# A change to a kernel

A Trainium2 kernel in Tile. Each change is traced through the code before it is run; then its result is given, and at the end why.

## The inputs

From the reference program:

~~~python
D_MODEL = 1024
BATCH = 1
SEQ = 512
DEPTH = 2
N_EVEN = (DEPTH + 1) // 2
N_ODD = DEPTH // 2
NORM_EPS = 1e-6
RG_WIDTH = D_MODEL
RG_HEADS = 8
RG_HEAD_DIM = RG_WIDTH // RG_HEADS
RG_CONV = 4
RG_C = 8.0
RG_CONV_LEFT = 2
SC_WIDTH = D_MODEL
SC_CONV = 3
SC_CONV_LEFT = 1
EVEN_IN = 2 * RG_WIDTH + 4 * SC_WIDTH
EVEN_MIX = RG_WIDTH + SC_WIDTH
GLA_HEADS = 4
GLA_KEY = D_MODEL // 2
GLA_VAL = D_MODEL
GLA_DK = GLA_KEY // GLA_HEADS
GLA_DV = GLA_VAL // GLA_HEADS
GLA_RANK = 16
GLA_NORMALIZER = 16.0
GLA_CHUNK = 64
ODD_IN = 2 * GLA_KEY + 2 * GLA_VAL + 2 * GLA_RANK
N_A_LAYERS = DEPTH // 2
N_B_LAYERS = DEPTH - N_A_LAYERS
HEAD_DIM = 64
SB_HEADS = D_MODEL // HEAD_DIM
NSA_HEADS = D_MODEL // HEAD_DIM
NSA_KV_HEADS = 4
NSA_GROUP = NSA_HEADS // NSA_KV_HEADS
N_BRANCHES = 3
ROPE_DIMS = HEAD_DIM // 4
ROPE_THETA = 500000.0
D_FF = -(-8 * D_MODEL // (3 * 256)) * 256
Q_BLOCK = 128
SEL_Q_BLOCK = 64
CMP_BLOCK = 32
CMP_STRIDE = 16
CMP_HIDDEN = 4 * HEAD_DIM
SEL_BLOCK = 64
def setup_inputs(seed=0):
    out = dict(first_inputs(seed))
    for name, value in second_inputs(seed + 1).items():
        if name != "x":
            out[name + "_2"] = value
    return out
def setup_inputs(seed=0):
    import zlib
    import numpy as np
    out = dict(_drawn_inputs(seed))
    spreads = {}
    factors = {'rg_gate_b': 8.0,
     'ffn1_norm_2': 8.0,
     'mix_norm_2': 6.218,
     'ffn2_norm_2': 8.0,
     'kv_norm_2': 8.0,
     'nsa_k_norm_2': 8.0,
     'cmp_pos_k_2': 8.0,
     'cmp_pos_v_2': 36.208,
     'nsa_q_norm_2': 8.0}
    for name, (base, spread) in spreads.items():
        noise = np.random.default_rng([zlib.crc32(name.encode()), seed]).standard_normal(out[name].shape)
        drawn = base * np.exp(spread * noise) if base else spread * noise
        out[name] = __import__('jax').numpy.asarray(drawn.astype(out[name].dtype))
    for name, factor in factors.items():
        out[name] = (out[name] * factor).astype(out[name].dtype)
    return out
~~~

## The kernel

This version passes the check below. Parts that the changes do not touch are left out, as marked.

~~~python
from contextlib import ExitStack, nullcontext
import numpy as np
import concourse.bass as bass
import concourse.tile as tile
from concourse import mybir
F32 = mybir.dt.float32
F32R = mybir.dt.float32r
AF = mybir.ActivationFunctionType
OP = mybir.AluOpType
AX = mybir.AxisListType
PSUM = bass.MemoryType.PSUM
T = 512
# ... lines 13 to 49 left out
class Kernel:
    def __init__(self, tc, A, start=None, stop=None):
        self.tc, self.nc, self.A, self.start, self.stop = tc, tc.nc, A, start, stop
    def tmp(self, w=512, dt=F32, name="tmp"):
        return self.tp.tile([128, w], dt, tag="tmp" if dt == F32 else "tmpr", name=name)
    def wload(self, src, n=2048, eng=None, high=True):
        nc = self.nc
        ws = self.sb.tile([128, n], F32, tag="ws", name="ws")
        wh = self.sb.tile([128, n], F32R, tag="wh", name="wh")
        wl = self.sb.tile([128, n], F32R, tag="wl", name="wl")
        with self.tc.high_priority() if high else nullcontext():
            nc.sync.dma_start(ws, src)
            for a in range(0, n, 1024):
                b = min(a + 1024, n)
                nc.scalar.activation(wh[:, a:b], ws[:, a:b], AF.Copy)
                (eng or nc.vector).tensor_tensor(wl[:, a:b], ws[:, a:b], wh[:, a:b].bitcast(F32), OP.subtract)
        return wh, wl
# ... lines 67 to 71 left out
    def hilo(self, src, hi, lo):
        self.nc.scalar.activation(hi, src, AF.Copy)
        self.nc.vector.tensor_tensor(lo, src, hi.bitcast(F32), OP.subtract)
    def hilo_new(self, src):
        t = [self.tmp(dt=F32R) for _ in range(2)]
        self.hilo(src, *t)
        return t
    def proj(self, w, x, width=256, nk=8, ms=None, mid=None):
        wh, wl = w
# ... lines 81 to 90 left out
        wh, wl = w
# ... lines 92 to 99 left out
    def sq_acc(self, N, src, m, s=FULL):
        nc = self.nc
        if m == 0:
            if s.start in (None, 0):
                N["acc"] = self.sb.tile([128, T], F32, tag="acc", name="acc")
            nc.scalar.activation(N["acc"][:, s], src, AF.Square)
        else:
            q = self.sb.tile([128, T], F32, tag="sq", name="sq")
            nc.scalar.activation(q[:, s], src, AF.Square)
# ... lines 109 to 119 left out
    def root(self, ps, y, t):
# ... lines 121 to 123 left out
        nc.scalar.activation(t, y, AF.Square)
        nc.vector.scalar_tensor_tensor(t, ps, 1024 * EPS, t, op0=OP.add, op1=OP.mult)
        nc.scalar.activation(y, y, AF.Copy, scale=-1.0 / 2048)
# ... lines 127 to 132 left out
        nc.vector.tensor_scalar(t, t, -0.5, 1.5, op0=OP.mult, op1=OP.add)
    def r_tok(self, R):
        nc = self.nc
        ps = self.pss.tile([128, 4, 128], F32, tag="ss", name="rt")
        for j in range(4):
            nc.tensor.transpose(ps[:, j, :], R[:, 128 * j:128 * j + 128], self.ident)
        r = self.cc["rtok"]
        nc.vector.tensor_copy(r, ps[:, :, 0])
        return r
    def xg_new(self):
        return (self.sb.tile([128, 8, T], F32R, tag="xh", name="xh"),
                self.sb.tile([128, 8, T], F32R, tag="xl", name="xl"))
    def xg(self, xg, m, g, s=FULL):
        nc = self.nc
        gc = self.prm[:, COL[g] + m:COL[g] + m + 1]
        nc.scalar.activation(xg[0][:, m, s], self.h[m][:, s], AF.Copy, scale=gc)
        nc.vector.scalar_tensor_tensor(xg[1][:, m, s], self.h[m][:, s], gc, xg[0][:, m, s].bitcast(F32),
                                       op0=OP.mult, op1=OP.subtract)
    def finish(self, m, g, s=FULL):
        if g is None:
            self.nc.sync.dma_start(self.A["out"][:, m, s], self.h[m][:, s])
            return
        if m == 0 and s.start in (None, 0):
            self.xn, self.N = self.xg_new(), {}
        self.xg(self.xn, m, g, s)
        self.sq_acc(self.N, self.h[m][:, s], m, s)
    def post(self, R, x, tag, g, nxt, s, ms=range(8)):
        nc = self.nc
        R, hp = R[:, :256], R[:, 256:]
        for m in ms:
            gc = self.prm[:, COL[g] + m:COL[g] + m + 1]
            t = self.tp.tile([128, 256], F32, tag=tag, name="xs")
            nc.sync.dma_start(t, x[:, m, s])
            h = self.h[m][:, s]
            pool = m % 2 == 0 and s == HALVES[0]
            y = h if pool else hp
            nc.vector.scalar_tensor_tensor(y, h, gc, R, op0=OP.mult, op1=OP.mult)
            (nc.gpsimd if pool else nc.vector).tensor_tensor(h, t, y, OP.add)
            self.finish(m, nxt, s)
    def out_post(self, lhs, Y, x, tags, g, nxt, ptags):
        nc = self.nc
        A, B = HALVES
        Rp = self.pj.tile([128, T], F32, tag=ptags[2], name="Rp")
        sums = [self.pj.tile([128, T], F32, tag=t, name="ss")[:, A] for t in (ptags[0], ptags[1])]
        roots = [self.sb.tile([128, T], F32, tag=t, name="root") for t in ("R", "acc")]
        sq = {}
        def out(m, s):
            ps = self.pj.tile([128, T], F32, tag="pj", name="y")
# ... lines 181 to 190 stand in the diff
            nc.tensor.matmul(sums[i], self.ones, sq.pop(m), start=start, stop=stop)
        def factor(i, R):
            y, t = (roots[i][:, s] for s in HALVES)
            nc.vector.scalar_tensor_tensor(R[:, A], t, -3072.0, y, op0=OP.add, op1=OP.mult)
            return R
        for m in range(8):
            out(m, A)
            if m in (3, 5, 7):
                total(0, m - 2, m == 3)
        a6, a7 = sq[6], sq[7]
        out(0, B)
        nc.tensor.matmul(sums[0], self.ones, a6, start=False, stop=False)
        out(1, B)
        nc.tensor.matmul(sums[0], self.ones, a7, start=False, stop=True)
        self.root(sums[0], roots[0][:, A], roots[0][:, B])
        R = factor(0, Rp)
        for m in range(2, 8):
            out(m, B)
            total(1, m - 2, m == 2)
            self.post(R, x, tags[1], g, nxt, A, range(max(m - 3, 0), m - 2) if m < 7 else range(4, 8))
        with self.tc.high_priority():
            total(1, 6)
            total(1, 7, stop=True)
            self.root(sums[1], roots[1][:, A], roots[1][:, B])
        def tail(tag, ptag):
            with self.tc.high_priority():
                R = factor(1, self.pj.tile([128, T], F32, tag=ptag, name="Rp"))
            self.post(R, x, tag, g, nxt, B)
        self.halves = tail
    def out_part(self, m, w, Y, first):
        wh, wl = w
        ps = self.pj.tile([128, T], F32, tag="pj", name="y")
        for k in range(4):
            c = slice(k * 512 + m % 4 * 128, k * 512 + m % 4 * 128 + 128)
            self.mm3(ps, (wh[:, c], wl[:, c]), Y[k], k == 0, k == 3)
        if first:
            self.nc.scalar.activation(self.h[m], ps, AF.Copy)
        else:
            self.nc.vector.tensor_tensor(self.h[m], ps, self.h[m], OP.add)
    def begin(self, ws, x, tag="pj", xs=None, extra=None):
        tags = [tag] * len(ws) if isinstance(tag, str) else tag
        out = [[self.pj.tile([128, T], F32, tag=t, name="pj") for _ in range(2)] for t in tags]
        ws = list(ws)
        halves = bool(self.halves)
        def product(n, k, s):
            wh, wl = ws[n]
            for m in range(2):
# ... lines 238 to 240 left out
        for n in range(len(ws)):
            for k in range(8):
# ... lines 243 to 247 left out
                if k == 4 and n + 1 < len(ws) and callable(ws[n + 1]):
                    ws[n + 1] = ws[n + 1]()
# ... lines 250 to 252 left out
        if halves:
            for k in range(8):
                for n in range(len(ws)):
# ... lines 256 to 262 left out
    def run(self):
        tc, nc, A = self.tc, self.nc, self.A
        with ExitStack() as stack:
            sb0 = stack.enter_context(tc.tile_pool(name="sb", bufs=1))
            self.dr = stack.enter_context(tc.tile_pool(name="dr", bufs=1, space=bass.MemoryType.DRAM))
            self.stack_ = stack
            self.sb = Bufs(sb0, {"ws": 2, "wh": 2, "wl": 2, "sq": 1, "acc": 2, "R": 1,
# ... lines 270 to 273 left out
            with tc.high_priority():
                ws, wh, wl = (self.sb.tile([128, 2048], dt, tag=t, name=t) for t, dt in (("ws", F32), ("wh", F32R), ("wl", F32R)))
                for m in range(8):
                    if m % 2 == 0:
                        nc.sync.dma_start(ws[:, 256 * m:256 * m + 512], A["ev_in"][0][:, 256 * m:256 * m + 512])
# ... lines 279 to 294 left out
            def first(m):
                s = slice(256 * m, 256 * m + 512)
                nc.scalar.activation(wh[:, s], ws[:, s], AF.Copy)
                nc.vector.tensor_tensor(wl[:, s], ws[:, s], wh[:, s].bitcast(F32), OP.subtract)
                for n in (m, m + 1):
                    self.finish(n, parts[a][2])
            self.w0 = wh, wl, first
# ... lines 302 to 311 left out
    def even(self):
        tc, nc, A, prm = self.tc, self.nc, self.A, self.prm
        POOL = (1, 5)
        self.log_exp()
        wh, wl, parts = self.w0
# ... lines 317 to 321 left out
        with tc.tile_pool(name="ev", bufs=1, reuse_waits="tile") as p0, tc.tile_pool(name="evp", bufs=1, space=PSUM, reuse_waits="tile") as pp:
            p = self.tp = Bufs(p0, {"tmp": 2, "tmpr": 2, "yh": 6, "yl": 6, "pad": 2, "sz": 3, "et": 12, "t4": 1, "th": 2,
# ... lines 324 to 370 left out
            def recurrence(i):
                G = groups[i]
                gh, gl = (p.tile([128, 1024], F32R, tag=t, name=t) for t in ("gh", "gl"))
                ws = self.sb.tile([128, 2048], F32, tag="ws", name="gs")[:, :1024]
                nc.sync.dma_start(ws, A["ev_gate"][i])
                nc.scalar.activation(gh, ws, AF.Copy)
                (nc.gpsimd if i else nc.vector).tensor_tensor(gl, ws, gh.bitcast(F32), OP.subtract)
                t4 = p.tile([128, 4, T], F32, tag="t4", name="t4")
                todo = []
                def second(m, d, t, th, a):
                    nc.vector.scalar_tensor_tensor(th, a, 1.0, th, op0=OP.add, op1=OP.mult)
                    nc.vector.tensor_scalar(a, th, -1.0, 1.0, op0=OP.mult, op1=OP.add)
                    nc.vector.scalar_tensor_tensor(t4[:, 2 * m + d, :], th, 2.0, th, op0=OP.subtract, op1=OP.mult)
# ... lines 384 to 418 left out
                for m in range(2):
# ... lines 420 to 422 left out
                    self.hilo(h, *G["Y"][m])
                    yield
            def first(i, m, ps):
# ... lines 426 to 431 left out
                self.hilo(ua, *ur)
# ... lines 433 to 444 left out
            def dense(i):
                G = groups[i]
                def products(n, w=None, ready=()):
                    w = w or self.wload(A["ev_in"][6 * i + n], eng=nc.gpsimd if n in POOL else None)
                    for m in range(2):
                        yield m, (ready[m] if m < len(ready) else self.proj(w, x, ms=[m])[0])
                def out(n):
                    w = self.wload(A["ev_out"][i - 1, n], eng=nc.gpsimd)
                    for m in range(4):
                        self.out_part(4 * n + m, w, groups[i - 1]["Y"], i == 1)
                        if m % 2:
                            yield
                if i:
                    for m, ps in products(0):
                        first(i, m, ps)
                        yield
                    w, ready = None, ()
                else:
                    pa = start()
                    w = self.wload(A["ev_in"][1], high=False)
                    ready = self.proj(w, x, ms=[0], mid=lambda: self.rstd(N))
                    for m in range(2):
                        first(i, m, pa[m])
                        if m == 0:
                            constants()
                        yield
                for m, ps in products(1, w, ready):
                    G["sz"].append(silu2(ps))
                    yield
                bs, vs = [], []
                for m, ps in products(2):
                    xb = et()
                    scaled(ps, xb)
                    bs.append(xb)
                    yield
                if i:
                    yield from out(0)
                for m, ps in products(3):
                    pad = padded(1, 3)
                    nc.vector.tensor_tensor(bs[m], bs[m], N["R"], OP.mult)
                    nc.vector.tensor_tensor(pad[:, 1:1 + T], ps, bs[m], OP.mult)
                    v = bs[m]
                    conv(pad, 3, "sc_w", 2 * i + m, None, v)
                    vs.append(v)
                    yield
                if i in (1, 2):
                    yield from out(1)
                for m, ps in products(4):
                    nc.vector.tensor_tensor(vs[m], vs[m], N["R"], OP.mult)
                    nc.vector.tensor_tensor(vs[m], ps, vs[m], OP.mult)
                    yield
                for m, ps in products(5):
                    sz = silu2(ps)
                    nc.vector.scalar_tensor_tensor(vs[m], vs[m], 0.5, sz, op0=OP.mult, op1=OP.mult)
                    G["Y"][2 + m] = [p.tile([128, T], F32R, tag=t, name=t) for t in (("yh", "yl") if i < 3 else ("uar", "uar"))]
                    self.hilo(vs[m], *G["Y"][2 + m])
                    yield
                if i == 3:
                    yield from out(1)
            groups = [{"ua": [], "ur": [], "sz": [], "Y": [None] * 4} for _ in range(4)]
# ... lines 505 to 511 stand in the diff
                            if next(r, 1):
                                steps.remove(r)
            for r in steps:
                for _ in r:
                    pass
            ws = self.sb.tile([128, 2048], F32, tag="ws", name="ws")
            nc.sync.dma_start(ws, A["ev_out"][3, 0])
            oh = p.tile([128, 4, T], F32R, tag="t4", name="oh").rearrange("p a b -> p (a b)")
            nc.scalar.activation(oh, ws, AF.Copy)
            W = []
            for k, t in enumerate(("gh", "gl")):
                c = slice(1024 * k, 1024 * k + 1024)
                ol = p.tile([128, 1024], F32R, tag=t, name="ol")
                nc.gpsimd.tensor_tensor(ol, ws[:, c], oh[:, c].bitcast(F32), OP.subtract)
                W.append((oh[:, c], ol))
            wh, wl = self.wload(A["ev_out"][3, 1])
            W += [(wh[:, :1024], wl[:, :1024]), (wh[:, 1024:], wl[:, 1024:])]
            self.w0 = self.wload(A["od_qk"][0])
            self.log_exp()
            self.out_post(lambda k, m: [t[:, 128 * m:128 * m + 128] for t in W[k]], groups[3]["Y"], A["x"], ("et", "et"), "even_post", "odd_pre", ("ss", "g", "g"))
    def odd(self):
        tc, nc, A, prm = self.tc, self.nc, self.A, self.prm
        x, N = self.xn, self.N
        with tc.tile_pool(name="od", bufs=1, reuse_waits="tile") as p0, \
                tc.tile_pool(name="odp", bufs=1, space=PSUM, reuse_waits="tile") as pp:
            p = self.tp = Bufs(p0, {"tmp": 6, "tmpr": 8, "gq": 4, "oh": 4, "ol": 4, "vh": 6, "vl": 6, "gr": 1, "qk": 4,
                                    "S": 3, "Sh": 8, "o": 2, "sm": 8})
            ps_ = self.pj = self.pss = Bufs(pp, {"pj": 2, "z": 1, "c": 3, "o": 2}, {"ss": "c"})
# ... lines 540 to 549 stand in the diff
                nc.vector.tensor_tensor(lr[:32], ps[:32], N["R"][:32], OP.mult)
                for g in (0, 64):
                    nc.scalar.activation(lrs[g:g + 32], lr[:32], AF.Copy)
                    nc.vector.tensor_tensor(lrs[g + 32:g + 64], lr[:32], lrs[:32].bitcast(F32), OP.subtract)
            def decay(h, d):
                ps = ps_.tile([128, T], F32, tag="z", name="z")
                nc.tensor.matmul(ps, wg[:, 512 * d + 128 * h:512 * d + 128 * h + 128], lrs, start=True, stop=True)
                b = prm[:, COL["b_gate"] + 4 * d + h:COL["b_gate"] + 4 * d + h + 1]
                u, z = self.tmp(), self.tmp()
                nc.scalar.activation(u, ps, AF.Abs, bias=b)
                nc.scalar.activation(u, u, AF.Exp, scale=-1.0)
                nc.scalar.activation(u, u, AF.Ln, bias=self.cc["one"][:, :1])
                nc.scalar.activation(z, ps, AF.Identity, bias=b)
                nc.vector.scalar_tensor_tensor(u, z, 0.0, u, op0=OP.min, op1=OP.subtract)
                o = slice(None) if d == 0 else slice(None, None, -1)
                nc.vector.tensor_tensor_scan(z[:, o], cg["reset"], u[:, o], 0.0, op0=OP.mult, op1=OP.add)
                mid, end = (63, 127) if d == 0 else (64, 0)
                sm = p.tile([128, 16], F32, tag="sm", name="sm")
                zb = blocks(z)
                nc.vector.tensor_tensor(blocks(u), zb, zb[:, :, mid:mid + 1].to_broadcast([128, 4, 128]), OP.subtract)
                nc.scalar.activation(sm[:, 0:4], zb[:, :, mid], AF.Exp, scale=1.0 / 16)
                nc.scalar.activation(z, u, AF.Exp, scale=1.0 / 16)
                nc.scalar.activation(u, u, AF.Exp, scale=-1.0 / 16)
                a, n = (0, 1) if d == 0 else (1, 0)
                nc.vector.tensor_tensor(sm[:, 4 + a:7 + a], zb[:, a:a + 3, end], sm[:, n:n + 3], OP.mult)
                return z, u, sm
            def scaled(h, d):
                e, u, _ = heads[h]["E"][d]
                q, k = heads[h]["qk"]
                nc.vector.tensor_tensor(u, k, u, OP.mult)
                nc.vector.tensor_tensor(e, q, e, OP.mult)
                K = [p.tile([128, T], F32R, tag="tmpr", name="gk") for _ in range(2)]
                Q = [p.tile([128, T], F32R, tag="gq", name="gq") for _ in range(2)]
                self.hilo(u, *K)
                self.hilo(e, *Q)
                heads[h]["Q"].append(Q)
                heads[h]["K"].append(K)
            def scores(h, d):
                H = heads[h]
                Q, K, u = H["Q"][d], H["K"][d], H["E"][d][1]
                pt = ps_.tile([128, 4, 128], F32, tag="c", name="kt")
                for j in range(4):
                    nc.tensor.transpose(pt[:, j, :], u[:, 128 * j:128 * j + 128], self.ident)
                KT = [p.tile([128, 4, 128], F32R, tag="tmpr", name="gt") for _ in range(2)]
                self.hilo(pt, *KT)
                ps = ps_.tile([128, 4, 128], F32, tag="c", name="A")
                for j in range(4):
                    s = slice(128 * j, 128 * j + 128)
# ... lines 598 to 603 left out
                if d:
                    nc.vector.tensor_tensor(t, H["A"][0], t, OP.add)
                    H["AT"] = [p.tile([128, T], F32R, tag="tmpr", name="at") for _ in range(2)]
                    self.hilo(t, *H["AT"])
            def state(h, d, a):
# ... lines 609 to 623 left out
                nc.scalar.activation(Sh, U, AF.Copy, scale=r[a])
                if a == 0:
                    X = p.tile([128, 256], F32, tag="S", name="S")
                    nc.scalar.activation(X, U, AF.Copy, scale=r[0])
                H["S"][d] = X
                nc.vector.scalar_tensor_tensor(Sl, U, r[a], Sh.bitcast(F32), op0=OP.mult, op1=OP.subtract)
                H["Ss"][d][n] = (Sh, Sl)
            def values(h):
                w = self.wload(A["od_v"][h])
                for j in range(4):
                    ps = self.proj_t(w, x, j)
                    f = rt[:, j:j + 1]
                    vh, vl = (p.tile([128, 256], F32R, tag=t, name=t) for t in ("vh", "vl"))
                    nc.scalar.activation(vh, ps, AF.Copy, scale=f)
                    nc.vector.scalar_tensor_tensor(vl, ps, f, vh.bitcast(F32), op0=OP.mult, op1=OP.subtract)
                    heads[h]["V"].append((vh, vl))
                    yield
            def gate(h):
                w = self.wload(A["od_r"][h])
                gr = heads[h]["gr"] = p.tile([128, 4, 256], F32, tag="gr", name="gr")
                for j in range(4):
                    ps = self.proj_t(w, x, j)
                    nc.scalar.activation(gr[:, j, :], ps, AF.Copy, scale=rt[:, j:j + 1])
                    if j < 3:
                        yield
                nc.scalar.activation(gr, gr, AF.Silu)
                self.log_exp()
                yield
            def outputs(h, half):
# ... lines 653 to 657 left out
                for j in (2 * half, 2 * half + 1):
# ... lines 659 to 664 left out
                    sq = p.tile([128, 256], F32, tag="o", name="sq")
                    nc.scalar.activation(sq, ps, AF.Square, accum_out=st[:, 0, j:j + 1])
# ... lines 667 to 670 left out
                    self.newton(ms, y, t)
                    nc.vector.tensor_tensor(y, y, t, OP.mult)
            def gated(h):
                H = heads[h]
                y, gr = H["st"][:, 2, :], H["gr"]
                pt = [ps_.tile([128, 4, 128], F32, tag="c", name="ot") for _ in range(2)]
                for j in range(4):
                    o = p.tile([128, 256], F32, tag="o", name="o")
                    nc.vector.scalar_tensor_tensor(o, H["o"][j], y[:, j:j + 1], gr[:, j, :], op0=OP.mult, op1=OP.mult)
                    for e in range(2):
                        nc.tensor.transpose(pt[e][:, j, :], o[:, 128 * e:128 * e + 128], self.ident)
                for e in range(2):
                    oh = p.tile([128, 4, 128], F32R, tag="oh", name="oh")
                    ol = p.tile([128, 4, 128], F32R, tag="ol", name="ol")
                    nc.scalar.activation(oh, pt[e], AF.Copy, scale=og[:, e:e + 1])
                    nc.vector.scalar_tensor_tensor(ol, pt[e], og[:, e:e + 1], oh.bitcast(F32), op0=OP.mult, op1=OP.subtract)
                    H["O"].append((oh.rearrange("p b t -> p (b t)"), ol.rearrange("p b t -> p (b t)")))
            def queries(h, ps=None):
                if ps is None:
                    w, ps = self.wload(A["od_qk"][h]), []
                    for m in range(2):
                        ps.append(ps_.tile([128, T], F32, tag="pj", name="pj"))
                        for k in range(8):
                            c = slice(k * 256 + m * 128, k * 256 + m * 128 + 128)
                            self.mm3(ps[m], (w[0][:, c], w[1][:, c]), (x[0][:, k, :], x[1][:, k, :]), k == 0, k == 7)
                            if k == 3 or (k == 7 and m == 0):
                                yield
                q, k = (p.tile([128, T], F32, tag="qk", name="qk") for _ in range(2))
                nc.vector.scalar_tensor_tensor(q, ps[0], 128.0 ** -0.5, N["R"], op0=OP.mult, op1=OP.mult)
                nc.vector.tensor_tensor(k, ps[1], N["R"], OP.mult)
                heads[h]["qk"] = q, k
                yield
            def out(h):
                wh, wl = self.wload(A["od_out"][h])
                for m in range(8):
                    ps = ps_.tile([128, T], F32, tag="pj", name="y")
                    for k, y in enumerate(heads[h]["O"]):
                        c = slice(k * 1024 + m * 128, k * 1024 + m * 128 + 128)
                        self.mm3(ps, (wh[:, c], wl[:, c]), y, k == 0, k == 1)
                    if h == 0:
                        nc.scalar.activation(self.h[m], ps, AF.Copy)
                    else:
                        nc.vector.tensor_tensor(self.h[m], ps, self.h[m], OP.add)
                    yield
            heads = [{"Q": [], "K": [], "KT": [], "A": [], "V": [], "S": {}, "Ss": ({}, {}), "o": [], "O": []} for _ in range(4)]
            ws = self.sb.tile([128, 1280], F32, tag="ws", name="ws")
            lrw = [p0.tile([128, 256], F32R, name=f"lrw{i}") for i in range(2)]
# ... lines 718 to 726 stand in the diff
                            low_rank)
            cg = p0.tile([128, _offsets(_CG)[1]], F32, name="cg")
            nc.sync.dma_start(cg, A["cg"])
            cg = Table(cg, _CG)
            og = p0.tile([128, 64], F32, name="og")
            nc.sync.dma_start(og[:, :2], A["od_g"])
            low_rank_parts(heads[0]["lr"])
            next(queries(0, ps[0]))
            rt = self.r_tok(N["R"])
            v0 = values(0)
            next(v0)
            heads[0]["E"] = [decay(0, d) for d in range(2)]
            next(queries(1, ps[1]))
            for _ in v0:
# ... lines 741 to 747 stand in the diff
            due.sort(key=lambda v: v[0])
            for t in range(49):
                h, i = divmod(t, 12)
                if h == 4:
                    while due:
                        next(due.pop(0)[1], None)
                if i == 0 and h:
                    gated(h - 1)
                if h == 4:
                    break
                if i < 2:
                    scaled(h, i)
                if i in (1, 2):
                    scores(h, i - 1)
                for d, a in {4: [(1, 0)], 5: [(1, 1)], 6: [(1, 2), (0, 0)], 9: [(0, 1)], 10: [(0, 2)]}.get(i, []):
                    state(h, d, a)
                if i in (7, 8) and h < 3:
                    heads[h + 1].setdefault("E", []).append(decay(h + 1, i - 7))
                if i in (8, 11):
                    outputs(h, i // 11)
                if t == 4:
                    resid = self.dr.tile([128, 8, T], F32, name="resid")
                    for m in range(8):
# ... lines 771 to 777 stand in the diff
                c = slice(k * 1024 + m * 128, k * 1024 + m * 128 + 128)
                return wh[:, c], wl[:, c]
            self.out_post(lhs, heads[3]["O"], resid, ("tmp", "qk"), "odd_post", "ffn1_0", ("c", "c", "o"))
    def sb_mixer(self):
        tc, nc, A = self.tc, self.nc, self.A
        x, N = self.xn, self.N
        with tc.tile_pool(name="sa", bufs=1, reuse_waits="tile") as p0, \
                tc.tile_pool(name="sap", bufs=1, space=PSUM, reuse_waits="tile") as pp:
            p = self.tp = Bufs(p0, {"tmp": 6, "tmpr": 8, "wt": 2, "wr": 6, "st": 12, "v": 5, "oh": 4, "ol": 4})
            ps_ = self.pj = self.pss = Bufs(pp, {"pj": 2, "z": 5, "o": 1}, {"ss": "o"})
            cs = p0.tile([128, 512], F32, name="cs")
            nc.sync.dma_start(cs, A["cs"])
            csr = p0.tile([128, 512], F32R, name="csr")
            nc.vector.tensor_copy(csr, cs)
            tri, neg, past, ident = (csr[:, 128 * j:128 * j + 128] for j in range(4))
            banks = [[(0, 0, 512)], [(1, 0, 384), (3, 384, 128)], [(2, 0, 256)]]
            place = {kb: (i, c, w) for i, bank in enumerate(banks) for kb, c, w in bank}
            heads = [{"z": {}, "L": {}, "w": {}} for _ in range(16)]
            V, O = {}, {}
            def st():
                return p.tile([128, T], F32R, tag="st", name="st")
            def logs(n, b):
                H, bank = heads[n], banks[b]
                q, kh, kl = H["qk"]
                W = sum(w for _, _, w in bank)
                z = H["z"][b] = ps_.tile([128, T], F32, tag="z", name="z")
                for i, (kb, c, w) in enumerate(bank):
                    s = slice(128 * kb, 128 * kb + 128)
                    nc.tensor.matmul(z[:, c:c + w], kh[:, s], q[:, 128 * kb:], start=i == 0, stop=False,
                                     skip_group_check=True)
                    nc.tensor.matmul(z[:, c:c + w], kl[:, s], q[:, 128 * kb:], start=False, stop=False,
                                     skip_group_check=True)
                    nc.tensor.matmul(z[:, c:c + 128], ident, past, start=False, stop=True, skip_group_check=True)
                u, L = (p.tile([128, T], F32, tag="tmp", name="lt") for _ in range(2))
                nc.scalar.activation(u[:, :W], z[:, :W], AF.Abs)
                nc.scalar.activation(u[:, :W], u[:, :W], AF.Exp, scale=-1.0)
                nc.scalar.activation(u[:, :W], u[:, :W], AF.Ln, bias=self.cc["one"][:, :1])
                nc.vector.scalar_tensor_tensor(L[:, :W], z[:, :W], 0.0, u[:, :W], op0=OP.max, op1=OP.add)
                H["L"][b] = lh, ll = [p.tile([128, T], F32R, tag="tmpr", name="lr") for _ in range(2)]
                nc.vector.tensor_copy(lh[:, :W], L[:, :W])
                nc.vector.tensor_tensor(ll[:, :W], L[:, :W], lh[:, :W].bitcast(F32), OP.subtract)
            def weights(n, b):
                H, bank = heads[n], banks[b]
                z, W = H["z"][b], sum(w for _, _, w in bank)
                for kb, c, w in bank:
                    for k2 in range(kb, 4):
                        i, c2, w2 = place[k2]
                        for t in range(2):
# ... lines 826 to 830 left out
                self.hilo(u[:, :W], wh[:, :W], wl[:, :W])
            def product(n):
# ... lines 833 to 843 left out
                nc.scalar.activation(t, o[:64], AF.Copy)
                nc.vector.tensor_tensor(t, o[64:], t, OP.add)
                nc.scalar.activation(oh, t, AF.Copy)
                nc.vector.tensor_tensor(ol, t, oh.bitcast(F32), OP.subtract)
            def values(i):
                w = self.wload(A["sb_v"][i])
                V[i] = []
                for j in range(4):
                    ps = self.proj_t(w, x, j).rearrange("p (h d) -> p h d", h=4)
                    f = rt[:, j:j + 1]
                    v = p.tile([128, 4, 2, 64], F32R, tag="v", name="v")
                    nc.scalar.activation(v[:, :, 0, :], ps, AF.Copy, scale=f)
                    nc.vector.scalar_tensor_tensor(v[:, :, 1, :], ps, f, v[:, :, 0, :].bitcast(F32), op0=OP.mult,
                                                   op1=OP.subtract)
                    V[i].append(v)
                    yield
            def pair(pr, ps=None):
                if ps is None:
                    w, ps = self.wload(A["sb_qk"][pr]), []
# ... lines 863 to 876 left out
            def out(i, ks=None):
                ks, last = ks or ((0, 1) if i < 3 else (0,)), ks
                if i not in W_out:
                    W_out[i] = self.wload(A["sb_out"][i])
                wh, wl = W_out[i]
                for m in range(8):
                    ps = ps_.tile([128, T], F32, tag="pj", name="y")
                    for k in ks:
                        s = slice(k * 1024 + m * 128, k * 1024 + m * 128 + 128)
                        self.mm3(ps, (wh[:, s], wl[:, s]), O[2 * i + k], k == ks[0], k == ks[-1])
                    nc.vector.tensor_tensor(self.h[m], ps, self.h[m], OP.add)
                    if last:
                        self.finish(m, "ffn2_0")
                    yield
            ps = self.begin([self.wload(A["sb_qk"][pr]) for pr in range(2)], x, "z")
# ... lines 892 to 900 left out
            for kind, i, n, a, b in dense:
                g = {"v": values, "q": pair, "o": out}[kind](i)
# ... lines 903 to 929 left out
    def stack(self, q, k, st, dma=False):
        nc = self.nc
        out = []
        for e in range(2):
            a, b = slice(64 * e, 64 * e + 64), slice(64 - 64 * e, 128 - 64 * e)
            qs = kh = kl = None
            if q is not None:
                qs = st()
                nc.scalar.activation(qs[a], q[a], AF.Copy)
                nc.vector.tensor_tensor(qs[b], q[a], qs[a].bitcast(F32), OP.subtract)
            if k is not None:
                kh, kl = st(), st()
                nc.scalar.activation(kh[a], k[a], AF.Copy)
                nc.vector.tensor_tensor(kl[a], k[a], kh[a].bitcast(F32), OP.subtract)
# ... lines 944 to 946 left out
                else:
                    nc.scalar.activation(kh[b], k[a], AF.Copy)
                    nc.gpsimd.tensor_tensor(kl[b], k[a], kh[a].bitcast(F32), OP.subtract)
# ... lines 950 to 955 left out
    def norm_rope(self, x, ss, cos, sin, sm, rp):
# ... lines 957 to 967 left out
        nc.vector.tensor_tensor(x1, x1, b, OP.subtract)
# ... lines 969 to 975 left out
    def heads_t(self, w, x, rt, gain, cos, sin, use, p, q, xt, tags=("pj",) * 4, wait=0):
# ... lines 977 to 981 left out
        for j in range(4):
            ps = self.proj_t(w, x, j, tags[j])
            if j % 2 == 0:
                sq = q.tile([128, T], F32, tag="sq", name="sqh").rearrange("p (h d) -> p h d", d=64)
            nc.scalar.activation(sq[:, 4 * (j % 2):4 * (j % 2) + 4], ps.rearrange("p (h d) -> p h d", d=64), AF.Square,
# ... lines 987 to 989 left out
            if j % 2:
                nc.vector.tensor_reduce(ss[:, 4 * j - 4:4 * j + 4], sq, AX.X, OP.add)
# ... lines 992 to 1007 left out
    def shared_kv(self):
        tc, nc, A, prm = self.tc, self.nc, self.A, self.prm
# ... lines 1010 to 1016 left out
        pt0 = self.late.enter_context(tc.tile_pool(name="kt", bufs=1, reuse_waits="tile"))
        pt_ = Bufs(pt0, {"xt": 2, "sm": 2, "rp": 2, "ht": 2, "hid": 2})
        with tc.tile_pool(name="kv", bufs=1, reuse_waits="tile") as p0, tc.tile_pool(name="kvq", bufs=1, space=PSUM, reuse_waits="tile") as pp:
            p = Bufs(p0, {"tmp": 4, "sq": 2, "tmpr": 4, "xs": 2, "xb": 2, "xp": 4, "vt": 1})
            self.tp = p
# ... lines 1022 to 1025 left out
            for pm in self.begin([self.wload(A["kv_w"][i]) for i in range(2)], x):
# ... lines 1027 to 1036 left out
            def values(br):
                w = self.wload(A["kv_w"][3 + 2 * br])
                vt = p.tile([128, 4, 4, 2, 64], F32R, tag="vt", name="vt")
                for j in range(4):
                    ps = self.proj_t(w, x, j).rearrange("p (g d) -> p g d", g=4)
                    vh, vl = (vt[:, :, j, i, :] for i in range(2))
                    nc.scalar.activation(vh, ps, AF.Copy, scale=rt[:, j:j + 1])
                    nc.vector.scalar_tensor_tensor(vl, ps, rt[:, j:j + 1], vh.bitcast(F32), op0=OP.mult, op1=OP.subtract)
                    if j == 3:
                        nc.sync.dma_start(self.vs[br].rearrange("g p f -> p g f"),
                                          vt.rearrange("p g j i d -> p g (j i d)").bitcast(F32))
                    yield
            def keys(br):
# ... lines 1050 to 1052 left out
                yield from self.heads_t(self.wload(A["kv_w"][2 + 2 * br]), x, rt, gains[1 + br], cos, sin, use, pt_, p,
                                        pt_.tile([128, 1024], F32, tag="xt", name="xt"))
            W2 = []
            for kind in "kv":
                ws = pt0.tile([128, 128], F32, name=f"w2{kind}")
                W2.append([pt0.tile([128, 128], F32R, name=f"w2{kind}{i}") for i in range(2)])
                nc.sync.dma_start(ws, A[f"c{kind}_w2"])
                self.hilo(ws, *W2[-1])
            def compress(i, kind):
                xs = raw[i]
                ps = self.pj.tile([128, 256], F32, tag="hid", name="hid")
                for c in range(4):
                    if c % 2 == 0:
                        w1 = self.wload(A[f"c{kind}_w1"][c // 2])
# ... lines 1067 to 1072 left out
                    self.hilo(xb, xh, xl)
# ... lines 1074 to 1088 left out
                if kind == "k":
                    hh, hl = self.tmp(256, F32R), self.tmp(256, F32R)
                    self.hilo(pt.rearrange("p e n -> p (e n)"), hh, hl)
# ... lines 1092 to 1099 left out
                    sq = self.tmp(64)
                    nc.scalar.activation(sq, po, AF.Square, accum_out=sm[:, 2, :1])
# ... lines 1102 to 1108 left out
                    self.hilo(pc, *self.kc)
                else:
                    hh = pt_.tile([128, 2, 4, 4, 32], F32R, tag="ht", name="hh")
                    hl = pt_.tile([128, 2, 4, 4, 32], F32R, tag="ht", name="hl")
                    for e in range(2):
                        src = pt[:, e, :].rearrange("p (g n) -> p g n", g=4)[:, :, None, :].to_broadcast([128, 4, 4, 32])
                        self.hilo(src, hh[:, e], hl[:, e])
# ... lines 1116 to 1121 left out
                    self.hilo(po, *self.vc)
                yield
            parts = {"k": keys(0), "K": keys(1), "v": values(0), "V": values(1),
# ... lines 1125 to 1132 left out
    def nsa(self):
        tc, nc, A = self.tc, self.nc, self.A
        x, N = self.xn, self.N
        with tc.tile_pool(name="ns", bufs=1, reuse_waits="tile") as p0, \
                tc.tile_pool(name="nsp", bufs=1, space=PSUM, reuse_waits="tile") as pp:
            p = self.tp = Bufs(p0, {"tmp": 2, "tmpr": 4, "xt": 1, "P": 9, "sm": 1, "rp": 1, "qst": 8, "kst": 6, "v": 3,
                                    "vm": 1, "c": 2, "c1": 10, "c16": 1, "b": 1, "sq": 1, "oh": 1, "ol": 1})
# ... lines 1140 to 1146 left out
            def gating():
                w = p.tile([128, 2048], F32R, tag="oh", name="w")
                wh, wl = w[:, :384], w[:, 384:768]
                ws = self.sb.tile([128, 384], F32, tag="ws", name="ws")
                with tc.high_priority():
                    nc.sync.dma_start(ws, A["ns_gate"])
                    self.hilo(ws, wh, wl)
                ps = ps_.tile([128, T], F32, tag="pj", name="gate")
# ... lines 1155 to 1159 left out
                nc.scalar.activation(t[:48], ps[:48], AF.Copy)
# ... lines 1161 to 1179 left out
            def values(g, br):
                t = p.tile([128, 4, 128], F32R, tag="v", name="v")
                nc.sync.dma_start(t.rearrange("p j d -> p (j d)").bitcast(F32), self.vs[br, g])
                return t
            def group(g):
                G = state[g] = {"q": [], "k": [keys(g, 0)], "v": [values(g, 0)]}
# ... lines 1186 to 1189 left out
                yield from self.heads_t(self.wload(A["ns_q"][g], eng=nc.gpsimd if g > 1 else None), x, rt, qg, cos, sin, use,
                                        p, p, xt, ["pj" if g else "S"] * 3 + ["pj"], 2)
            def compressed(g):
                qs = state[g]["q"]
                sc = self.tmp()
                for r in range(4):
# ... lines 1196 to 1198 left out
                    nc.scalar.activation(sc[32 * r:32 * r + 32], ps[:32], AF.Copy)
# ... lines 1200 to 1211 left out
                nc.vector.tensor_tensor(pv, pv, mx[:, :, None].to_broadcast([128, 16, 32]), OP.subtract)
# ... lines 1213 to 1228 left out
                self.hilo(pt, *C)
# ... lines 1230 to 1262 left out
            def product(u, n, kb, W):
# ... lines 1264 to 1273 left out
                if len(G["v"]) == br:
                    G["v"].append(values(g, 1))
                for i in range(2):
                    nc.tensor.matmul(o, G["v"][br][:, kb, :], W[i], start=False, stop=last and i == 1, skip_group_check=True)
                if last:
# ... lines 1279 to 1281 left out
                    nc.scalar.activation(t[:64], o[:64], AF.Copy)
# ... lines 1283 to 1287 left out
                    nc.scalar.activation(hi, b2, AF.Copy)
                    nc.vector.tensor_tensor(lo, b2, hi.bitcast(F32), OP.subtract)
            def out(hf, s):
                O = state["O"]
                for n in range(2):
                    w = W_out.get((hf, n)) or self.wload(A["ns_out"][hf, n], eng=nc.gpsimd)
                    W_out[hf, n] = w
                    wh, wl = w
                    for m in range(4):
                        ps = ps_.tile([128, T], F32, tag="pj", name="y")[:, s]
                        for k in range(4):
                            c = slice(k * 512 + m * 128, k * 512 + m * 128 + 128)
                            self.mm3(ps, (wh[:, c], wl[:, c]), (O[0][:, k, s], O[1][:, k, s]), k == 0, k == 3)
                        h = self.h[4 * n + m][:, s]
                        nc.vector.tensor_tensor(h, ps, h, OP.add)
                        if hf:
                            self.finish(4 * n + m, "ffn2_1", s)
                        yield
# ... lines 1306 to 1353 left out
    def ffn(self, f, nxt):
        tc, nc, A = self.tc, self.nc, self.A
        x, N = self.xn, self.N
        with tc.tile_pool(name=f"ffn{f}", bufs=1, reuse_waits="tile") as p0, \
                tc.tile_pool(name=f"ffnp{f}", bufs=1, space=PSUM, reuse_waits="tile") as pp:
            p = self.tp = Bufs(p0, {"uh": 6, "ul": 6, "ft": 6, "tmp": 2, "tmpr": 2})
# ... lines 1360 to 1364 left out
            for hf, n in ((0, 6), (1, 5)):
                U = []
                for j in range(n):
                    if c == 0 and callable(self.halves):
                        wa, wb = self.w0, lambda: self.wload(A[f"ffn_in{f}"][1], high=False)
                    else:
                        wa, wb = (self.wload(A[f"ffn_in{f}"][2 * c + i]) for i in range(2))
# ... lines 1372 to 1375 left out
                    for m in range(2):
# ... lines 1377 to 1384 left out
                        self.hilo(u, uh[:, m, :], ul[:, m, :])
# ... lines 1386 to 1390 left out
                for m in range(8):
                    wh, wl = self.wload(A[f"ffn_out{f}{hf}"][m], 256 * n)
# ... lines 1393 to 1406 left out
    def __init__(self, pool, bufs, same={}):
        self.pool, self.bufs, self.same = pool, bufs, same
    def tile(self, shape, dt, tag, name):
        tag = self.same.get(tag, tag)
        return self.pool.tile(shape, dt, tag=tag, name=name, bufs=self.bufs[tag])
# ... lines 1412 to 1441 left out
    I = {k: np.asarray(v) for k, v in I.items()}
# ... lines 1443 to 1477 left out
    qk = w[:, :2048].reshape(1024, 2, 8, 128).transpose(0, 2, 1, 3).reshape(1024, 2048)
# ... lines 1479 to 1500 left out
    A = {k[3:]: nc.dram_tensor(k, v.shape, mybir.dt.from_np(v.dtype), kind="ExternalInput").ap() for k, v in a.items()}
# ... lines 1502 to 1507 left out
~~~

## The check

Each version is built for the chip and then run in the instruction-level simulator with its race detector on. The run must end, and the outputs must be finite and agree with the reference within bounds. A version can fail by a data race, a semaphore race, a deadlock, NaN or inf, wrong values, a read of memory that it has not written, or a refusal by the build. The simulator fills memory that was never written with NaN and refuses most reads of bytes that still belong to an earlier tile. Tile gives a tile its slot at its first write; tiles of one tag take their slots in the order in which the code first writes them, while other ready work may be reordered; a deadlock over slots is found when the kernel is built. The race detector takes semaphore waits and drains, with what follows from them, as order. Queue order serves between TensorE's matmuls and transposes, except in the row-tile case below; on another engine it does not order a compute instruction's write after an earlier compute instruction's read, whatever the distance. It also counts as data races, when nothing orders them, two engines on one PSUM bank and 32-partition quadrant, reads included; two matmuls from different row tiles of one tiling mode into one bank and quadrant; and two Pool instructions in which different Q7 cores both read or both write the same 16 partitions, the cores being counted from each operand's start partition. A wait on an engine's compute instruction covers its earlier compute instructions. Most reads of SBUF or PSUM bytes last written under another tensor's name are refused, padding included.

## Change 1, to the kernel above

~~~diff
--- before.py
+++ after.py
@@ -181,10 +181,10 @@
             for k, y in enumerate(Y):
                 self.mm3(ps[:, s], lhs(k, m), [t[:, s] for t in y], k == 0, k == len(Y) - 1)
             h = self.h[m][:, s]
+            q = sq[m] = self.tp.tile([128, 256], F32, tag=tags[0], name="sqy")
             with self.tc.high_priority() if s == B else nullcontext():
                 nc.vector.tensor_tensor(h, ps[:, s], h, OP.add)
-            q = sq[m] = self.tp.tile([128, 256], F32, tag=tags[0], name="sqy")
-            nc.scalar.activation(q, h, AF.Square)
+                nc.scalar.activation(q, h, AF.Square)
             if s == A and m % 2 and m < 7:
                 nc.gpsimd.tensor_tensor(q, q, sq[m - 1], OP.add)
         def total(i, m, start=False, stop=False):
@@ -505,7 +505,7 @@
             steps = []
             for i in range(4):
                 for n, _ in enumerate(dense(i)):
-                    if n == 2:
+                    if n == (3 if i == 1 else 2):
                         steps.append(recurrence(i))
                     if steps:
                         for r in steps[:1]:
@@ -540,10 +540,13 @@
             def blocks(t):
                 return t.rearrange("p (b t) -> p b t", t=128)
             def low_rank():
+                self.hilo(wlr[:, :256], *lrw)
                 ps = ps_.tile([128, T], F32, tag="z", name="lr")
                 for k in range(8):
                     s = slice(32 * k, 32 * k + 32)
                     self.mm3(ps[:32], (lrw[0][:, s], lrw[1][:, s]), (x[0][:, k, :], x[1][:, k, :]), k == 0, k == 7)
+                nc.scalar.activation(wg, wlr[:, 256:], AF.Copy)
+                nc.vector.tensor_tensor(wg[64:], wlr[64:, 256:], wg[64:].bitcast(F32), OP.subtract)
                 heads[0]["lr"] = ps
             def low_rank_parts(ps):
                 lr = self.tmp()
@@ -718,9 +721,7 @@
             wg = p0.tile([128, 1024], F32R, name="wg")
             lrs = p0.tile([128, T], F32R, name="lrs")
             nc.sync.dma_start(ws, A["od_lr"])
-            self.hilo(ws[:, :256], *lrw)
-            nc.scalar.activation(wg, ws[:, 256:], AF.Copy)
-            nc.vector.tensor_tensor(wg[64:], ws[64:, 256:], wg[64:].bitcast(F32), OP.subtract)
+            wlr = ws
             if self.start == "odd":
                 self.w0 = self.wload(A["od_qk"][0])
             ps = self.begin([self.w0, lambda: self.wload(A["od_qk"][1], high=False)], x, ("pj", "o"), ("tmp", "c"),
@@ -741,7 +742,7 @@
                 pass
             dense = [(gate(0), 4, 0, 3), (queries(2), 4, 4.5, 12), (values(1), 4, 10, 16), (gate(1), 4, 16, 20),
                      (out(0), 8, 20, 22), (queries(3), 4, 19, 25), (values(2), 4, 24, 27.5), (gate(2), 4, 25, 34),
-                     (out(1), 8, 31, 36.5), (values(3), 4, 36, 39), (gate(3), 4, 41.5, 46.5), (out(2), 8, 44.5, 53)]
+                     (out(1), 8, 31, 36.5), (values(3), 4, 36, 39), (gate(3), 4, 41.5, 46.5), (out(2), 8, 46.5, 54.5)]
             due = []
             for g, n, a, b in dense:
                 due += [(a + (b - a) * i / n, g) for i in range(n)]
@@ -771,7 +772,7 @@
                         nc.sync.dma_start(resid[:, m, :], self.h[m])
                 if t == 46:
                     wh, wl = self.wload(A["od_out"][3])
-                    self.w0 = self.wload(A["ffn_in0"][0])
+                    self.w0 = self.wload(A["ffn_in0"][0], eng=nc.gpsimd)
                 while due and due[0][0] < t + 1:
                     next(due.pop(0)[1], None)
             def lhs(k, m):
~~~

### Trace

1. The hunks in order.
 - Hunk 1, `out_post`: the `tile()` call for `q` (tag `et` in the even layer, `tmp` in the odd one) moves above the add into `h`, and the Square moves under high priority for half B.
 - Hunk 2, `even`: `recurrence(1)` joins `steps` at n = 3 instead of n = 2. It touches tags `gh`, `gl`, `ws`, `t4`, `yh` and `yl`.
 - Hunk 3, `low_rank`: the split of `od_lr` into `lrw` and `wg` now happens here, reading `wlr`.
 - Hunk 4, `odd`: the old split is removed and `wlr = ws` is set before `begin`.
 - Hunk 5, `due`: `out(2)` moves from (44.5, 53) to (46.5, 54.5). This touches tags `ws`, `wh`, `wl` and `pj`.
 - Hunk 6, t == 46: the subtract in the `ffn_in0` load goes to Pool.

2. Hunk 1. Does the earlier `tile()` call change slot order? A slot is given at the first write, which is `nc.scalar.activation(q, h, AF.Square)`, still after the add that writes `h`. The order of first writes within `tags[0]` is the same as before. For half A the context is `nullcontext()`. For half B, Square reads `h` after the add through a tracked dependency. The statement `nc.gpsimd.tensor_tensor(q, q, sq[m - 1], OP.add)` stays after Square, and `a6, a7 = sq[6], sq[7]` is bound after the A loop. Only priority changes.

3. Hunk 2. Can `Y[0]` or `Y[1]` of group 1 still be None when read? `dense(1)` yields 2 + 2 + 2 + 2 (out 0) + 2 + 2 (out 1) + 2 + 2 = 16 times, n = 0..15. With the start at n = 3 there are 13 calls in `dense(1)`. Six more come at n = 0..5 of `dense(2)`, before its `out(0)` reads `groups[1]["Y"]`, making 19. `recurrence(0)` has n = 2..11 of `dense(0)`, which is 10 calls, plus 6, making 16, and that suffices in the passing code. Since `steps[:1]` runs only the oldest generator, the shift matters only if `recurrence(0)` has ended by n = 2 of `dense(1)`, that is within 13 calls; 13 calls are fewer than 19.

4. Hunk 2, slots. `yh` has 6: four from group 0 are read until `out(1)` (n = 10, 11), and two are free for `Y[0]` and `Y[1]` of group 1. The other two, at n = 14 and 15, are written after those reads in the code. `sz` has 3: two are held by `G["sz"]` and one passes through `silu2` at n = 14, 15. Lines 384 to 418 are left out, so the exact `et` count cannot be formed here.

5. Hunks 3 and 4. Who writes `lrw` and `wg` before they are read? `wlr` is bound before `begin`, and `heads[0]["lr"]`, set at the end of `low_rank`, is read straight after `begin`, so `low_rank` has run inside it. `lrw` is written at the top of `low_rank`, ahead of the matmuls. `wg` is written there too, and its first reader outside `low_rank` is `decay`, called after `low_rank_parts`. Shapes: 1280 − 256 = 1024 columns, the width of `wg`. Both SBUF inputs of the subtract start at partition 64, the same quadrant, as the Trainium skill's VectorE page asks.

6. Hunks 3 and 4, tag `ws`, 2 slots. The od_lr tile is now held until `low_rank`. `begin` loads `od_qk[1]` in the meantime, which takes the slot of `od_qk[0]`, whose readers are the finished split of `self.w0`. The next load, `values(0)`, comes after `low_rank` in the code. No cycle arises there.

7. Hunk 5. The eight times of `out(2)` are 46.5 + i × 8/8: 46.5, 47.5, …, 53.5. `gate(3)` has 41.5, 42.75, 44 and 45.25. At t = 45 the test `due[0][0] < t + 1` is 46.5 < 46, false. At t = 46 (h = 3, i = 10) it is 46.5 < 47, true. So the first `next` on `out(2)`, which runs `wh, wl = self.wload(A["od_out"][h])`, occurs at t = 46. In the old schedule 44.5 < 45 placed it at t = 44.

8. Where does that sit relative to the block `if t == 46:`? The block stands above the `while due` loop in the same trip. The code order of loads is therefore `od_out[3]`, then `ffn_in0[0]`, then `od_out[2]`. Formerly it was `od_out[2]`, `od_out[3]`, `ffn_in0[0]`.

9. Are there slots for three loads? `self.sb = Bufs(sb0, {"ws": 2, "wh": 2, "wl": 2, ...` gives two each. `gate(3)` is past its last product by t = 45, so `od_out[3]` and `ffn_in0[0]` take both `wh` slots. The first write of the third `wh` needs one of them released. `ws` is not the obstacle, since it frees after the split.

10. When is the `wh` of `od_out[3]` released? Its readers are the matmuls in `out_post`, through `lhs`, which returns `wh[:, c], wl[:, c]`. That call stands after the t loop, after the rest of the eight parts of `out(2)` is drained at h == 4. Could the scheduler run those matmuls first? They write `ps = self.pj.tile([128, T], F32, tag="pj", name="y")`, and tag `pj` has 2 slots first written in code order. The `pj` tiles of `out(2)` come first, and their first write is `self.mm3(ps, (wh[:, c], wl[:, c]), y, ...)` with the weights of `od_out[2]`. So `out_post` waits for `out(2)`. Even were a PSUM tile free, finishing needs `h` in order: `nc.vector.tensor_tensor(h, ps[:, s], h, OP.add)` follows the adds of `out(2)`.

11. Could the other slot, that of `ffn_in0[0]`, free up? `self.w0` is read in `ffn`, on inputs that `out_post` makes through `finish`. That lies later still. High priority does not help: all three loads have it, and the order within a tag is fixed.

12. The cycle: the first write of `wh` for `od_out[2]` waits for the release of `od_out[3]` or `ffn_in0[0]`. The release of `od_out[3]` waits for the `out_post` matmuls. Those wait on tag `pj` for the tiles of `out(2)`. `out(2)` waits for `wh` of `od_out[2]`. No schedule breaks it.

13. Hunk 6. The Pool subtract reads `ws` and `wh` in SBUF and writes `wl` in SBUF, as other loads with `eng=nc.gpsimd` do; PSUM is not involved, so the operand placement is legal.

14. Weighing: the other hunks close on printed lines, apart from the `et` count. The slot cycle on `wh` and `wl` is certain and independent of timing, and a slot deadlock is found when the kernel is built, before any run could show another fault. The forecast is a deadlock.

Verdict before the run: it deadlocks (chance of passing: 3 in 100).

### Result

The version deadlocked.

~~~text
DeadlockException: Deadlock detected!
Tile xs_5926 (needed by I-5927, InstDMACopy from kernel.py::165) is waiting for a slot of tag 'qk' of pool 'od' (bufs=4); all of that tag's slots are held by xs_5845, xs_5866, xs_5886, xs_5906.
Tile wh_5580 (needed by I-5583, InstActivation from kernel.py::64) is waiting for a slot of tag 'wh' (without tag= or offset=, a tile's tag is its name) of pool 'sb' (bufs=2); all of that tag's slots are held by wh_5564, wh_5572.
Tile ws_6281 (needed by I-6284, InstDMACopy from kernel.py::61) is waiting for a slot of tag 'ws' (without tag= or offset=, a tile's tag is its name) of pool 'sb' (bufs=2); all of that tag's slots are held by ws_5579, ws_6079.
If the tiles on a line above must be live at the same time, raise bufs= for their tag or give some of them another tag.
  line 1504, in kernel: with tile.TileContext(nc) as tc:
~~~

## Trying a fix

Steps 8, 9 and 12 found it: `wh_5580` is the `od_out[2]` tile, and `wh_5564` and `wh_5572`, those of `od_out[3]` and `ffn_in0[0]`, hold both slots (bufs=2). Moving the two loads to t == 47 restores their order and keeps the new times of `out(2)`.

~~~diff
--- before.py
+++ after.py
@@ -771,5 +771,5 @@
                     for m in range(8):
                         nc.sync.dma_start(resid[:, m, :], self.h[m])
-                if t == 46:
+                if t == 47:
                     wh, wl = self.wload(A["od_out"][3])
                     self.w0 = self.wload(A["ffn_in0"][0], eng=nc.gpsimd)
~~~

The first `next` on `out(2)` stays at t = 46, so `od_out[2]` takes its slot before `od_out[3]`, and `ffn_in0[0]` waits only for `out(2)`, as in the passing version. The trip t = 47 exists and precedes the break at t = 48, so `wh`, `wl` and `self.w0` are set. The other tags in the message sit downstream. Remaining risk is a hidden race or slot fault from the other hunks, partly behind left-out lines; a pass is likely. Chance of passing: 88 in 100.

The patched version passed the check.

The run confirms that loading `od_out[2]` before the two later weights breaks the slot cycle; the patch cures the fault for the check and was not run on a chip. It adds no wait of its own. It gives up one trip of head start in the code for `od_out[3]` and `ffn_in0[0]`; moving the block below the `while due` loop at t = 46 would also put `od_out[2]` first. No run tested the other hunks alone.

## Why change 1 failed

Tile's rule that tiles of one tag are first written in code order decides the case, together with the two slots that `self.sb` gives tag `wh`. Before the change, the start time 44.5 put the first step of `out(2)` in trip t = 44, two trips ahead of the fixed loads. Its weights then had a slot, which came free once its own matmuls had run.

On a chip. The build stops while the instructions are being ordered, so no program exists and nothing reaches a chip.

The trace in hindsight. Steps 7 to 12 decided it, and the message confirms the blocked tag. The `ws` line of the message agrees with step 9: the blocked load did get its staging tile, likely `ws_5579`, and holds it only because its split cannot run without `wh`. Steps 3 and 4 rest partly on left-out lines of `recurrence` and on the unprinted `silu2`, and steps 5 and 6 on where `begin` calls `low_rank`. The patched version keeps all those hunks and passes, so their doubts, the `et` count among them, close for this check.

To carry over. When a start time in a schedule moves a weight load, work out the trip in which it fires and its place against fixed loads in that trip. If the tag's slots are then filled by tiles whose last readers must wait for the moved work, through data or through another tag's slots, the order closes a cycle.
